# A change to a kernel

A Trainium2 kernel in Tile. Each change is traced through the code before it is run; then its result is given, and at the end why.

## The inputs

From the reference program:

~~~python
D_MODEL = 1024
BATCH = 1
SEQ = 1024
DEPTH = 2
MEM_LEN = 256
N_MIXERS = 4
GROUP_WIDTH = D_MODEL // N_MIXERS
HEAD_DIM = 64
GROUP_HEADS = GROUP_WIDTH // HEAD_DIM
Q_BLOCK = 128
RET_CHUNK = 128
RET_THETA = 10000.0
CONV_WIDTH = 4
LRU_C = 8.0
RWKV_W_RANK = 64
RWKV_A_RANK = 64
RWKV_V_RANK = 32
RWKV_G_RANK = 128
RWKV_GN_EPS = 64e-5
XATTN_HEADS = 4
XATTN_HEAD_DIM = D_MODEL // XATTN_HEADS
D_FF = 4 * D_MODEL
NORM_EPS = 1e-6
FOX_WIDTH = 3 * GROUP_WIDTH + GROUP_HEADS
LRU_WIDTH = 2 * GROUP_WIDTH
RWKV_WIDTH = 3 * GROUP_WIDTH + RWKV_W_RANK + RWKV_A_RANK + RWKV_G_RANK
RET_WIDTH = 4 * GROUP_WIDTH
FOX_OFF = 0
LRU_OFF = FOX_OFF + FOX_WIDTH
RWKV_OFF = LRU_OFF + LRU_WIDTH
RET_OFF = RWKV_OFF + RWKV_WIDTH
IN_WIDTH = RET_OFF + RET_WIDTH
kernel_name = 'hybrid_parallel_heads_decoder'
F32 = jnp.float32
~~~

The reference program's inputs, by name, type and shape:

~~~text
x: float32 [1, 1024, 1024]
mem: float32 [1, 256, 1024]
norm_mix_pre: float32 [2, 1024]
norm_mix_post: float32 [2, 1024]
norm_xa_pre: float32 [2, 1024]
norm_xa_post: float32 [2, 1024]
norm_mem: float32 [2, 1024]
norm_mlp_pre: float32 [2, 1024]
norm_mlp_post: float32 [2, 1024]
w_in: float32 [2, 1024, 3332]
w_out: float32 [2, 1024, 1024]
fox_f_bias: float32 [2, 4]
lru_conv_w: float32 [2, 4, 256]
lru_conv_b: float32 [2, 256]
lru_ra_w: float32 [2, 4, 64, 64]
lru_ra_b: float32 [2, 256]
lru_ri_w: float32 [2, 4, 64, 64]
lru_ri_b: float32 [2, 256]
lru_lambda: float32 [2, 256]
rwkv_mu: float32 [2, 1024]
rwkv_w0: float32 [2, 256]
rwkv_w2: float32 [2, 64, 256]
rwkv_a0: float32 [2, 256]
rwkv_a2: float32 [2, 64, 256]
rwkv_g2: float32 [2, 128, 256]
rwkv_k_k: float32 [2, 256]
rwkv_k_a: float32 [2, 256]
rwkv_r_k: float32 [2, 4, 64]
rwkv_gn_w: float32 [2, 256]
rwkv_gn_b: float32 [2, 256]
rwkv_v0: float32 [1, 256]
rwkv_v1: float32 [1, 256, 32]
rwkv_v2: float32 [1, 32, 256]
ret_gn_w: float32 [2, 256]
xa_wq: float32 [2, 1024, 1024]
xa_wk: float32 [2, 1024, 1024]
xa_wv: float32 [2, 1024, 1024]
xa_wo: float32 [2, 1024, 1024]
mlp_w1: float32 [2, 1024, 4096]
mlp_w2: float32 [2, 4096, 1024]
~~~

## The kernel

This version passes the check below. Parts that the changes do not touch are left out, as marked.

~~~python
from contextlib import ExitStack
from itertools import islice
import concourse.bass as bass
import concourse.tile as tile
from concourse import mybir
F32 = mybir.dt.float32
F32R = mybir.dt.float32r
BF16 = mybir.dt.bfloat16
AF = mybir.ActivationFunctionType
ALU = mybir.AluOpType
AX = mybir.AxisListType
PSUM = bass.MemoryType.PSUM
DRAM = bass.MemoryType.DRAM
D = 1024
S = 1024
MEM = 256
L = 2
G = 256
FF = 4096
EPS = 1e-6
GN_EPS = 64e-5
NT = S // 128
# ... lines 23 to 29 stand in the diff
RN = 1
ER, YT = 2, "ddrr"
DQ = ("sync", "sync", "gpsimd")
N0, N1, LRU_N, RET0, NF = 3, (3, 3, 3, 3), 3, 20, 4
SIDE, N2, RETQ, MEM0, MR = 5, 3, 3, 5, 2
def _pp_layout():
    off = 0
    for name, n in (
        ("mu", 8), ("w0", 2), ("a0", 2), ("k_k", 2), ("k_a", 2), ("r_k", 2), ("v0", 2),
        ("conv_w", 8), ("conv_b", 2), ("ra_b", 2), ("ri_b", 2), ("lam", 2), ("ret_w", 2),
        ("gn_w", 4), ("gn_b", 4), ("f_b", 4),
    ):
# ... lines 42 to 45 left out
def seq(*gens):
    for g in gens:
        yield from g
class Counted:
# ... lines 50 to 53 left out
    def __next__(self):
        next(self.gen)
# ... lines 56 to 65 left out
class Kern:
    def __init__(self, ctx, tc, I, out):
        self.tc = tc
        self.nc = tc.nc
        self.I = I
# ... lines 71 to 73 left out
        self.sm = pool("sm", bufs=2)
        self.big = pool("big", bufs=1)
        self.ps = pool("ps", bufs=1, space=PSUM)
        self.dr = pool("dr", bufs=1, space=DRAM)
        self.n = 0
        self.regctx = None
        self.nb = {"h": 16, "r": 16, "wr": 2, "wh": 5, "wl": 5, "x": 2, "xs": 2, "g": 2}
        self.npb = {"d": 2, "u": 4, "r": 2}
    def nm(self, s):
        self.n += 1
        return f"{s}_{self.n}"
    def open_region(self, name):
        if self.regctx is not None:
            self.regctx.close()
        self.regctx = ExitStack()
        self.reg = self.regctx.enter_context(self.tc.tile_pool(name=self.nm("reg" + name), bufs=1, reuse_waits="tile"))
    def slot(self, tag, shape=(128, 1024), dtype=F32, name="t"):
        return (self.reg if tag == "r" else self.big).tile(list(shape), dtype, name=self.nm(name), tag=tag, bufs=self.nb[tag])
    def psum(self, tag, shape=(128, 512), name="p"):
        full = self.ps.tile([128, 512], F32, name=self.nm(name), tag="ps_" + tag, bufs=self.npb[tag])
        n = 1
        for s in shape[1:]:
            n *= s
        ap = full[0:shape[0], 0:n]
        if len(shape) == 3:
            ap = ap.rearrange("p (a b) -> p a b", a=shape[1])
# ... lines 100 to 107 stand in the diff
        return self.nc.sync.dma_start(out, in_)
    def dma1(self, out, in_):
        return getattr(self.nc, DQ[0]).dma_start(out, in_)
    def dma2(self, out, in_):
        return getattr(self.nc, DQ[1]).dma_start(out, in_)
    def dma3(self, out, in_):
        return getattr(self.nc, DQ[2]).dma_start(out, in_)
    def consts(self):
        nc = self.nc
        self.ident = self.cst.tile([128, 128], F32, name="ident")
        self.dma(self.ident, self.I["ident"])
        self.identb = self.cst.tile([128, 128], BF16, name="identb")
        nc.vector.tensor_copy(self.identb, self.ident)
        self.neghalf = self.cst.tile([128, 16], F32, name="neghalf")
        nc.vector.memset(self.neghalf, -0.5)
    def more_consts(self):
        nc = self.nc
        cm = self.slot("xs", (128, 128), name="cm")
        self.dma(cm, self.I["cmask"])
        self.cmaskb = self.cst.tile([128, 128], BF16, name="cmaskb")
        nc.vector.tensor_copy(self.cmaskb, cm)
        self.pp = self.cst.tile([128, L, NPP], F32, name="pp")
        self.dma(self.pp, self.I["pp"].rearrange("l p n -> p l n"))
        self.pd = self.cst.tile([128, L, 24], F32, name="pd")
# ... lines 132 to 142 left out
        nc.scalar.activation(t, t, AF.Exp, scale=-1.0)
# ... lines 144 to 154 left out
    def split(self, h, lo, src):
        self.nc.scalar.copy(h, src)
        self.nc.vector.tensor_tensor(lo, src, h, ALU.subtract)
    def wunit(self, src, n=1024, tags=("wh", "wl")):
        raw = self.slot("wr", name="wraw")
        self.dma(raw[:, 0:n], src)
        h = self.slot(tags[0], dtype=F32R, name="wh")
        lo = self.slot(tags[1], dtype=F32R, name="wl")
        self.split(h[:, 0:n], lo[:, 0:n], raw[:, 0:n])
        return h, lo
    def mm3(self, ps, wh, wl, xh, xl, first, last):
        mm = self.nc.tensor.matmul
        mm(ps, wh, xl, start=first, stop=False)
        mm(ps, wh, xh, start=False, stop=False)
        mm(ps, wl, xh, start=False, stop=last)
    def dense_fm_y(self, units, hT, evac, groups=()):
        units = list(units)
        n = len(units)
        order = []
        for size in [*groups] + [1] * (n - sum(groups)):
            i = len(order) // 2
            order += [(j, half) for half in (0, 1) for j in range(i, i + size)]
        ws, done = [], 0
        def fetch(to):
            while len(ws) < min(to, n, done + 5):
                ws.append(tuple(w.rearrange("p (k c) -> p k c", k=8) for w in self.wunit(units[len(ws)][1])))
        fetch(1)
        yield
        for i, half in order:
            fetch(i + 4)
            wh, wl = ws[i]
            ps = self.psum("d")
            for k in range(8):
                xh, xl = hT[half][k // 2]
                self.mm3(ps, wh[:, k], wl[:, k], xh[:, k % 2], xl[:, k % 2], k == 0, k == 7)
                if k < 7:
                    yield
            done += half
            evac(units[i][0], half, ps)
            yield
    def mm3m(self, ps, xh, xl, wh, wl, first, last):
        mm = self.nc.tensor.matmul
        mm(ps, xl, wh, start=first, stop=False)
        mm(ps, xh, wh, start=False, stop=False)
        mm(ps, xh, wl, start=False, stop=last)
    def rstd(self, ss, eps=None, k=1, ph=""):
        P = self.nc.gpsimd
        r = self.small([128, k], "rs" + ph, 3)
        if eps is not None:
            P.tensor_scalar(ss, ss, eps, None, ALU.add)
        P.tensor_tensor(r, ss, self.neghalf[:, 0:k], ALU.pow)
        return r
# ... lines 207 to 215 left out
    def scaled(self, x, g, tag="xs"):
        nc = self.nc
        xs = self.slot(tag, name="xsn")
        ss = self.small([128, 1], "ssn", 3)
        nc.scalar.activation(xs, x, AF.Square, scale=D ** -0.5, accum_out=ss)
        r = self.rstd(ss, EPS)
        nc.vector.scalar_tensor_tensor(xs, x, r, g, ALU.mult, ALU.mult)
        return xs
    def turn(self, xs, dst, c0, pst="u"):
        nc = self.nc
        for b in range(2):
            pt = self.psum(pst, (128, 4, 128), "pt")
            for j in range(4):
                k = 4 * b + j
                nc.tensor.transpose(pt[:, j, :], xs[:, k * 128:(k + 1) * 128], self.ident)
            for j in range(2):
                h, lo = dst(2 * b + j)
                self.split(h[:, :, c0:c0 + 128], lo[:, :, c0:c0 + 128], pt[:, 2 * j:2 * j + 2, :])
    def pre_norm(self, x, g, dst, c0):
        self.turn(self.scaled(x, g), dst, c0)
    def post_norm(self, ya, yb, x, g, pst="u"):
        nc = self.nc
        V = nc.vector
        ss = self.small([128, 2], "ssp", 3)
        jk = self.psum(pst, name="junk")
        nc.scalar.activation(jk, ya, AF.Square, scale=D ** -0.5, accum_out=ss[:, 0:1])
        nc.scalar.activation(jk, yb, AF.Square, scale=D ** -0.5, accum_out=ss[:, 1:2])
        s1 = self.small([128, 1], "ssq", 3)
        V.scalar_tensor_tensor(s1, ss[:, 0:1], EPS, ss[:, 1:2], ALU.add, ALU.add)
        r = self.rstd(s1)
        yg = ((ya, slice(0, 512)), (yb, slice(512, 1024)))
        for y, sl in yg:
# ... lines 248 to 269 stand in the diff
                u = self.wunit(w[n, kp], tags=("wh", "wl") if n == 0 else (tw, tw))
                ws[n].append(tuple(t.rearrange("p (k c) -> p k c", k=2) for t in u))
        weights(0)
        yield
        gp = gn = None
        late = []
        def products(ps, n, m, ks, start, stop):
            for k in ks:
                wh, wl = ws[n][k // 2]
                self.mm3m(ps, m[0][:, k], m[1][:, k], wh[:, k % 2], wl[:, k % 2], k == start, k == stop)
                if k != ks[-1]:
                    yield
        def load(tt, i0, i1, m):
            raw = self.slot("wr", (128, 2 * (i1 - i0), 128), name="mraw")
            for i in range(i0, i1):
                self.dma(raw[:, 2 * (i - i0):2 * (i - i0) + 2],
                         src[i][:, :, 128 * tt:128 * tt + 128].rearrange("a p t -> p a t"))
            self.split(m[0][:, 2 * i0:2 * i1], m[1][:, 2 * i0:2 * i1], raw)
        operand = lambda: tuple(self.slot(tw, (128, 8, 128), F32R, name="mt") for _ in range(2))
        for half in range(2):
            ops, y0 = [], []
            if half == 0 and early:
                for j in range(4):
                    ops.append(operand())
                    load(j, 1, 4, ops[j])
                    y0.append(self.psum(pst[0][j]))
# ... lines 296 to 299 left out
                raw = self.slot("wr", (128, 2, 512), name="mraw")
                self.dma(raw, src[0][:, :, 0:512].rearrange("a p t -> p a t"))
                for j in range(4):
                    self.split(ops[j][0][:, 0:2], ops[j][1][:, 0:2], raw[:, :, 128 * j:128 * j + 128])
                    yield from products(y0[j], 0, ops[j], range(2), None, 1)
                    yield
            for n in range(len(y0) // 4, 2):
                for j in range(4):
                    tt = 4 * half + j
                    if n == 0 and half == 0 and first:
                        ops.append(first[j])
                    elif n == 0:
                        ops.append(operand())
                        load(tt, 0, 4, ops[j])
                    elif ws[1] == []:
                        weights(1)
                        gp = self.gain(*gpost)
                        gn = self.gain(*gpre)
                    elif half == 1 and j == 0:
                        next(nxt)
                    ps = self.psum(pst[1] if n else pst[0][j])
                    yield from products(ps, n, ops[j], range(8), 0, 7)
                    if n == 0:
                        y0.append(ps)
                    else:
                        x = self.load_x(xin, tt)
                        self.post_norm(y0[j], ps, x, gp, pst[2])
# ... lines 327 to 335 stand in the diff
        gn = self.gain(0, 0)
        x += [self.load_x(self.xd[0], tt, "r") for tt in range(2, 4)]
        late = []
        for tt in range(NT):
            if tt >= 4:
                x.append(self.load_x(self.xd[0], tt, "r"))
            late.append((self.scaled(x[tt], gn, "r"), tt))
            if tt < 4:
                self.turn_late(late, dst, "h")
            if tt == 1:
                next(nxt)
        self.finish(late, dst, "h", "u", nxt, FIN[0])
    def w_in_fm(self, l, units, hT, dsts):
        nc = self.nc
        W = self.I["w_fm"]
        def evac(m, half, ps):
            st = self.slot("xs", (128, 512), name="spl")
            nc.scalar.activation(st, ps, AF.Copy, scale=0.125 if m in (8, 9) else 1.0)
            self.dma(dsts[m][:, 512 * half:512 * half + 512], st)
        yield from self.dense_fm_y([(m, W[l, m]) for m in units], hT, evac, GRP[0])
    def w_in_tm(self, hT, w, dst, ahead):
        nc = self.nc
        ws = []
        for kp in range(4):
            ws.append(tuple(t.rearrange("p (k c) -> p k c", k=2) for t in self.wunit(w[kp])))
            if kp < ahead:
                yield
        for tt in range(NT):
            half, c0 = tt // 4, (tt % 4) * 128
            ps = self.psum("d")
            for k in range(8):
                xh, xl = hT[half][k // 2]
                wh, wl = ws[k // 2]
# ... lines 369 to 376 left out
    def w_in_vf(self, l, hT, dst):
        nc = self.nc
        W = self.I["w_vf"]
        ws = []
        for k0, n in ((0, 3), (3, 3), (6, 2)):
            h, lo = self.wunit(W[l, :, k0 * 260:(k0 + n) * 260], n * 260)
# ... lines 383 to 385 left out
        for tt in range(NT):
            half, c0 = tt // 4, (tt % 4) * 128
            ps = self.psum("d", (128, 260))
            for k in range(8):
                xh, xl = hT[half][k // 2]
                wh, wl = ws[k]
# ... lines 392 to 398 left out
    def q(self, shape=(128, 2, 256), name="rq", dtype=F32):
        return self.reg.tile(list(shape), dtype, name=self.nm(name), tag="q", bufs=32)
# ... lines 401 to 412 left out
        st.update(halo=halo, M=M, msk=c[:, 0:128], bon=c[:, 128:256],
                  sel=c[0:4, 256:512].rearrange("p (a b) -> p a b", a=2), scm=sc[:, 0:256], m16=sc[:, 256:288],
                  w2a2=w[:, 0:256], g2=w[:, 256:512])
# ... lines 416 to 420 left out
    def rwkv_prep(self, st, qr, o):
        nc = self.nc
        V, A, P, T = nc.vector, nc.scalar, nc.gpsimd, nc.tensor
# ... lines 424 to 428 left out
        R = self.q
        BON = st["bon"]
        o["qr"] = qr
        def shifted(i, E):
            raw = R(name="raw")
# ... lines 434 to 445 left out
        wg = shifted(3, V)
# ... lines 447 to 468 left out
        A.activation(c2(cum), c2(cum), AF.Exp, scale=-1.0)
# ... lines 470 to 513 left out
        AR = [R((128, 4, 2, 64), name="AR") for _ in range(2)]
# ... lines 515 to 528 left out
        o.update(AR=AR)
# ... lines 530 to 550 left out
        X = [R((128, 4, 128), name="X") for _ in range(2)]
# ... lines 552 to 557 left out
        o.update(Aa=Aa, Ar=Ar, X=X, td=td)
# ... lines 559 to 590 left out
    def rwkv_solve(self, st, o):
        nc = self.nc
        V, A, P, T = nc.vector, nc.scalar, nc.gpsimd, nc.tensor
        R = self.q
        Aa, td, qr = o["Aa"], o["td"], o["qr"]
        B = R((32, 2, 16, 16), name="Tb")
# ... lines 597 to 599 left out
        W = [R((128, 2, 2, 2, 64), name="W") for _ in range(2)]
# ... lines 601 to 697 left out
        o.update(Rs=Rs, W=W, AkV=AkV)
        yield
    def rwkv_chain(self, st, o):
        nc = self.nc
        V, A, P, T = nc.vector, nc.scalar, nc.gpsimd, nc.tensor
        AR, Ar, X, Rs, W, AkV, pend = (o[n] for n in ("AR", "Ar", "X", "Rs", "W", "AkV", "pend"))
# ... lines 704 to 736 left out
    def rwkv_out(self, st, o):
        nc = self.nc
        V, A, P, T = nc.vector, nc.scalar, nc.gpsimd, nc.tensor
# ... lines 740 to 747 left out
        sq = o["W"][0].rearrange("p c a h i -> p (c a h) i")
        A.activation(sq, Y3, AF.Square, scale=0.125)
        ss = self.small([128, 8], "lnv", 1)
# ... lines 751 to 768 left out
    def lru(self, l, proj, mixd):
        nc = self.nc
        V, A, P, T = nc.vector, nc.scalar, nc.gpsimd, nc.tensor
# ... lines 772 to 826 left out
    def ret(self, l, tmq, tmv, mixd):
        nc = self.nc
        V, A, P, T = nc.vector, nc.scalar, nc.gpsimd, nc.tensor
        H = lambda shape=(128, 512), name="re": self.q(shape, name)
# ... lines 831 to 842 left out
        hd = lambda ap: ap.rearrange("p (h d) -> p h d", h=4)
# ... lines 844 to 900 left out
        def finish(tt, x, vg, xc, xs, qk):
            if tt % 4 == 0:
                out[0] = [H((128, 512), name="ost") for _ in range(2)]
            ost = out[0]
            y, sg = xs[:, 256:512], xc[:, 256:512]
            ss = self.small([128, 4], "ress", 2)
            V.tensor_reduce(ss, hd(xs[:, 0:256]), AX.X, ALU.add)
            r = self.rstd(ss, EPS, 4, "t")
            V.tensor_tensor(hd(y), hd(y), r.unsqueeze(2).to_broadcast([128, 4, 64]), ALU.mult)
            V.tensor_tensor(y, y, sg, ALU.mult)
            py = self.psum("r", (128, 2, 128))
            for ct in range(2):
                T.transpose(py[:, ct], y[:, 128 * ct:128 * ct + 128], self.ident)
                A.activation(ost[ct][:, (tt % 4) * 128:(tt % 4) * 128 + 128], py[:, ct], AF.Copy,
                             scale=self.half(l, "ret_w", ct))
            if tt % 4 == 3:
                t0 = 512 * (tt // 4)
                for ct in range(2):
                    self.dma2(mixd[3][ct][:, t0:t0 + 512], ost[ct])
        st = {}
        for tt in range(NT + 2):
# ... lines 922 to 929 left out
    def fox_gates(self, l, vfd, cd):
        nc = self.nc
        V, A, P, T = nc.vector, nc.scalar, nc.gpsimd, nc.tensor
        f = self.small([128, 8, 4], "fz", 1)
        for tt in range(NT):
            self.dma(f[:, tt], vfd[tt][:, 256:260])
        o, _ = PP["f_b"]
# ... lines 937 to 939 left out
        A.activation(e, e, AF.Exp, scale=-1.0)
        A.activation(e, e, AF.Ln, bias=1.0)
# ... lines 942 to 961 left out
    def fox(self, l, qkd, vfd, cd, mixd):
        nc = self.nc
        V, A, P, T = nc.vector, nc.scalar, nc.gpsimd, nc.tensor
        n = [0]
        def H(shape=(128, 1024), dtype=F32, name="fo"):
# ... lines 967 to 977 left out
        def load(h):
            ct, rows = h // 2, slice(64 * (h % 2), 64 * (h % 2) + 64)
            lo, hi = slice(0, 64), slice(64, 128)
# ... lines 981 to 1002 left out
        def row_max(h, b):
            q1, q2, k1, k2 = qk[h]
            mc = self.small([128, 4], "fmc", 3)
            for j in range(4):
# ... lines 1007 to 1009 left out
                for bb in range(b + 1):
                    n = min(512, 128 * (qi + 1) - 512 * bb)
                    last = bb == b
# ... lines 1013 to 1029 left out
        def weights(h, b):
            q1, q2, k1, k2 = qk[h]
            pT[h, b] = []
            for kt in range(4 * b + 4):
                p = self.q((128, 512), name="fpt")
                q0 = max(0, 128 * kt - 512 * b)
                ps = self.psum("u", (128, 512))
                diag = kt >= 4 * b
                ks, qs = slice(128 * kt, 128 * kt + 128), slice(512 * b + q0, 512 * b + 512)
                T.matmul(ps[:, q0:512], k1[:, ks], q1[:, qs], start=True, stop=False)
                T.matmul(ps[:, q0:512], k2[0:97, ks], q2[0:97, qs], start=False, stop=not diag)
                if diag:
                    T.matmul(ps[:, q0:q0 + 128], self.cmaskb, self.identb, start=False, stop=True)
                A.activation(p[:, q0:512], ps[:, q0:512], AF.Exp)
                pT[h, b].append(p)
                yield
        def values(h, b):
            p = pT.pop((h, b))
            po = self.psum(FT[1], (128, 4, 65))
            for j in range(4):
                last = 4 * b + j
# ... lines 1051 to 1070 left out
        def pipe(units):
            last = None
            for u in units + [None]:
                yield from alternate(*([weights(*u)] if u else []), *([values(*last)] if last else []))
                last = u
# ... lines 1076 to 1088 left out
    def mem_kv(self, l, kd, vd):
        nc = self.nc
        V, A, P, T = nc.vector, nc.scalar, nc.gpsimd, nc.tensor
# ... lines 1092 to 1100 left out
        ws = [self.wunit(self.I["xa_wk"][l, 0])]
        yield
        ws += [self.wunit(self.I["xa_wk"][l, m]) for m in (1, 2)]
        for m in range(8):
            if m + 3 < 8:
                ws.append(self.wunit(self.I["xa_wk"][l, m + 3]))
            wh, wl = (w.rearrange("p (k c) -> p k c", k=8) for w in ws[m])
            ps = self.psum("d", (128, 256))
            for k in range(8):
                xh, xl = mT[k // 4]
# ... lines 1111 to 1116 left out
        for n in range(2):
            ws = [self.wunit(self.I["xa_wv"][l, n, kp]) for kp in range(4)]
            ws = [tuple(t.rearrange("p (k c) -> p k c", k=2) for t in u) for u in ws]
            for mt in range(2):
                ps = self.psum("d")
                for k in range(8):
                    xh, xl = mT[k // 4]
                    wh, wl = ws[k // 2]
                    sl = slice(128 * mt, 128 * mt + 128)
# ... lines 1126 to 1130 left out
    def xattn(self, l, hT, kv, od, after, first):
        nc = self.nc
        V, A, P, T = nc.vector, nc.scalar, nc.gpsimd, nc.tensor
        q = [None] * 4
        def evac(m, half, ps):
            h = m // 2
            if q[h] is None:
                q[h] = [[self.slot("h", (128, 2, 512), F32R, name="xq") for _ in range(2)] for _ in range(2)]
            qh, ql = (t[:, m % 2] for t in q[h][half])
            A.activation(qh, ps, AF.Copy, scale=1.0 / 16)
            V.scalar_tensor_tensor(ql, ps, 1.0 / 16, qh, ALU.mult, ALU.subtract)
        def memory(h):
            raw = self.slot("wr", (128, 2, 2, 256), name="kvraw")
# ... lines 1144 to 1149 left out
        def scores(h, half, tp, m):
            qh, ql = q[h][half]
            ps = self.psum("u", (128, 2, 256))
            for j in range(2):
                sl = slice(128 * (2 * tp + j), 128 * (2 * tp + j) + 128)
# ... lines 1155 to 1159 left out
            sm = self.small([128, 2], "xsm", 3)
# ... lines 1161 to 1167 left out
        def turn(tp, p, ph, pl):
            pt = self.psum("u", (128, 2, 2, 128))
            for j in range(2):
                for mt in range(2):
                    T.transpose(pt[:, mt, j], p[:, j, 128 * mt:128 * mt + 128], self.ident)
            sl = slice(256 * tp, 256 * tp + 256)
            self.split(ph[:, :, sl], pl[:, :, sl], pt.rearrange("p m j t -> p m (j t)"))
# ... lines 1175 to 1187 left out
        def first_tiles():
            for tt in range(4):
                raw = self.slot("wr", (128, 6, 128), name="mraw")
# ... lines 1191 to 1198 left out
        for _ in range(QPRE + 1):
# ... lines 1200 to 1204 left out
        for k in range(len(steps) + 2):
            n = 8 if k < 8 or k >= 12 else 4
            if k == 12:
                next(after)
            if k == 14:
                for _ in fill:
                    pass
# ... lines 1212 to 1217 left out
            for _ in range(n // 2):
                next(fill, None)
            if 1 <= k <= len(steps):
                h, half, tp = steps[k - 1]
                if tp == 0:
                    pT[h, half] = [self.slot("h", (128, 2, 512), F32R, name="xpT") for _ in range(2)]
                turn(tp, p.pop(k - 1), *pT[h, half])
            if k >= 2 and steps[k - 2][2] == 1:
                h, half, tp = steps[k - 2]
                values(h, half, m[h], *pT.pop((h, half)))
            if k == 15:
# ... lines 1229 to 1289 stand in the diff
        self.xd = [tiles(I["x"])] + [[self.dram([128, D], "x") for _ in range(NT)] for _ in range(3 * L - 1)]
        self.xd.append(tiles(self.out))
        self.open_region("k")
        hT = [None, None]
        first = self.first(0, hT)
        self.first_norm(hT, first[0])
        vfirst = None
        for l in range(L):
            hT, first = self.layer(l, hT, vfirst, *first)
            vfirst = self.vout
        self.regctx.close()
    def first(self, l, hT):
        pj = [self.dram([128, S], "pj") for _ in range(16)]
        return Counted(self.w_in_fm(l, (6, 7, 2, 3, 0, 1, 4, 5, 12, 13, 14, 15, 8, 9, 10, 11), hT, pj)), pj
    def layer(self, l, hT, vfirst, first, pj):
        I = self.I
        mixd = [self.dram([2, 128, S], "mx") for _ in range(4)]
        tq = [self.dram([128, 512], "tq") for _ in range(NT)]
        tv = [self.dram([128, 512], "tv") for _ in range(NT)]
        vf = [self.dram([128, 260], "vf") for _ in range(NT)]
        vout = [self.dram([128, S], "vo") for _ in range(2)]
        self.vout = vout
        self.open_region("m")
        def weave(chains, fill, n):
            while chains:
                chains = [c for c in chains if next(c, self) is not self]
# ... lines 1316 to 1319 left out
        def dense():
# ... lines 1321 to 1352 left out
            for x in fox:
                if x == "mem":
                    break
                for _ in range(MEM0):
                    next(mem)
                    yield
            tail = False
            for i, _ in enumerate(fox):
                yield
                if i % MR == 0 and next(mem, mem) is not mem:
                    yield
                elif i % ER == 0 and tm[1] == 9 and not tail:
                    tail = next(mix) == "wait"
                    yield
            yield from mem
        def ret():
            while tm[0] < RET0 or tm[1] < RETQ:
                yield
            yield from self.ret(l, tq, tv, mixd)
        tm = [0, 0]
        retg = ret()
        kv = [self.dram([128, 4, 256], "kd") for _ in range(2)], [self.dram([128, D], "vd") for _ in range(2)]
        x = self.xd[3 * l:3 * l + 4]
        od = [self.dram([2, 128, S], "xo") for _ in range(4)]
        hX, hM, hN = [None, None], [None, None], [None, None]
# ... lines 1378 to 1384 stand in the diff
            next(first)
        if l == 0:
            self.more_consts()
        st = self.rwkv_setup(l, pj, vout, vfirst, mixd)
        fill = dense()
        oq = [{} for _ in range(4)]
        weave([seq(self.rwkv_prep(st, 0, oq[0]), self.rwkv_solve(st, oq[0]))], fill, N0)
        for i in range(4):
            tm[1] = i
            ch = [seq(self.rwkv_chain(st, oq[i]), self.rwkv_out(st, oq[i]))]
            if i < 3:
                ch.append(seq(self.rwkv_prep(st, i + 1, oq[i + 1]), self.rwkv_solve(st, oq[i + 1])))
# ... lines 1397 to 1399 left out
        for _ in fill:
            pass
        self.open_region("a")
        for _ in seq(mix, xattn, after, mlp):
            pass
        return hN, nxt
def _host(inp):
    import numpy as np
    f = np.float32
    g = {k: np.asarray(v) for k, v in inp.items()}
    A = {}
    A["x"] = np.ascontiguousarray(g["x"][0])
    A["mem"] = np.ascontiguousarray(g["mem"][0])
    A["gains"] = np.stack([g["norm_mix_pre"], g["norm_mix_post"], g["norm_xa_pre"], g["norm_xa_post"],
                           g["norm_mlp_pre"], g["norm_mlp_post"], g["norm_mem"]], axis=1)
    def stat(w):
        l, k, n = w.shape
        return np.ascontiguousarray(
            w.reshape(l, k // 128, 128, n // 128, 128).transpose(0, 3, 2, 1, 4)).reshape(l, n // 128, 128, k)
    def mov(w):
        l, k, n = w.shape
        return np.ascontiguousarray(
            w.reshape(l, k // 256, 2, 128, n // 512, 512).transpose(0, 4, 1, 3, 2, 5)
        ).reshape(l, n // 512, k // 256, 128, 1024)
    w = g["w_in"]
    F, LR, RW, RE = 0, 772, 1284, 2308
    A["w_fm"] = stat(np.concatenate([w[:, :, RW:RW + 1024], w[:, :, 0:512], w[:, :, LR:LR + 512]], axis=2))
    vf = w[:, :, 512:772]
    A["w_vf"] = np.ascontiguousarray(vf.reshape(L, 8, 128, 260).transpose(0, 2, 1, 3)).reshape(L, 128, 2080)
    A["w_ret"] = mov(w[:, :, RE:RE + 1024])
    A["w_out"] = mov(g["w_out"])
    A["xa_wo"] = mov(g["xa_wo"])
    A["xa_wv"] = mov(g["xa_wv"])
# ... lines 1433 to 1439 stand in the diff
    rw[:, :, 256:512] = g["rwkv_g2"]
    rw[1:, :, 512:576] = g["rwkv_v1"].reshape(L - 1, 2, 128, 32).transpose(0, 2, 1, 3).reshape(L - 1, 128, 64)
    rw[1:, 0:32, 576:832] = g["rwkv_v2"]
    A["rw_w"] = rw
    lw = np.zeros((L, 128, 2, 2, 64), f)
    for i, nme in enumerate(("lru_ra_w", "lru_ri_w")):
        for h in range(4):
            ct, o = h // 2, 64 * (h % 2)
            lw[:, o:o + 64, i, ct] = g[nme][:, h]
    A["lru_w"] = lw.reshape(L, 128, 256)
    pp = np.zeros((L, 128, NPP), f)
    def put(name, v, l0=0):
        o, n = PP[name]
        v = np.asarray(v)
        pp[l0:, :, o:o + n] = v.reshape(v.shape[0], n, 128).transpose(0, 2, 1)
# ... lines 1455 to 1457 left out
    put("r_k", g["rwkv_r_k"].reshape(L, 256))
    put("v0", g["rwkv_v0"], 1)
    put("conv_w", g["lru_conv_w"].reshape(L, 1024))
# ... lines 1461 to 1488 left out
    half = 32
# ... lines 1490 to 1501 left out
        ps = slice(64 * (h % 2), 64 * (h % 2) + 64)
# ... lines 1503 to 1519 left out
~~~

## The check

Each version is built for the chip and then run in the instruction-level simulator with its race detector on. The run must end, and the outputs must be finite and agree with the reference within bounds. A version can fail by a data race, a semaphore race, a deadlock, NaN or inf, wrong values, a read of memory that it has not written, or a refusal by the build. The simulator fills memory that was never written with NaN and refuses most reads of bytes that still belong to an earlier tile. Tile gives a tile its slot at its first write; tiles of one tag take their slots in the order in which the code first writes them, while other ready work may be reordered; a deadlock over slots is found when the kernel is built.

## Change 1, to the kernel above

~~~diff
--- before.py
+++ after.py
@@ -23,7 +23,7 @@
 PP = {}
 LAG = 2
 P80 = 80
-FIN = (5, 8, 10, 8)
+FIN = (5, 8, 8, 8)
 GRP = ((3,), (3, 1, 1, 1, 2))
 QPRE = 32
 FT = "uuuu"
@@ -100,8 +100,8 @@
         elif len(shape) == 4:
             ap = ap.rearrange("p (a b c) -> p a b c", a=shape[1], b=shape[2])
         return ap
-    def small(self, shape, tag, bufs=2):
-        return self.sm.tile(list(shape), F32, name=self.nm(tag), tag=tag, bufs=bufs)
+    def small(self, shape, tag, bufs=2, dtype=F32):
+        return self.sm.tile(list(shape), dtype, name=self.nm(tag), tag=tag, bufs=bufs)
     def dram(self, shape, name):
         return self.dr.tile(list(shape), F32, name=self.nm(name), tag=self.nm("d" + name))
     def dma(self, out, in_):
@@ -248,22 +248,24 @@
             V.tensor_tensor(y, y, g[:, sl], ALU.mult)
         for y, sl in yg:
             V.scalar_tensor_tensor(x[:, sl], y, r, x[:, sl], ALU.mult, ALU.add)
-    def turn_late(self, late, dst, tag, pst="u"):
+    def turn_late(self, late, dst, tag, pst="u", turn=None):
         xs, tt = late.pop(0)
+        if turn and tt >= 4:
+            return turn(xs, tt, pst)
         half, c0 = tt // 4, (tt % 4) * 128
         if tt % 4 == 0:
             dst[half] = self.hT_half(tag)
         self.turn(xs, lambda kp: dst[half][kp], c0, pst)
-    def finish(self, late, dst, tag, pst, nxt, n):
+    def finish(self, late, dst, tag, pst, nxt, n, turn=None):
         while late:
             for _ in range(n):
                 next(nxt)
-            self.turn_late(late, dst, tag, pst)
+            self.turn_late(late, dst, tag, pst, turn)
     def load_x(self, xd, tt, tag="x"):
         x = self.slot(tag, name="x")
         self.dma(x, xd[tt])
         return x
-    def out_proj(self, w, src, gpost, gpre, xin, xout, tw, tag, dst, nxt, n_nxt, first=None, early=False, pst=("uuuu", "d", "r")):
+    def out_proj(self, w, src, gpost, gpre, xin, xout, tw, tag, dst, nxt, n_nxt, first=None, early=False, pst=("uuuu", "d", "r"), turn=None):
         ws = [[], []]
         def weights(n):
             for kp in range(4):
@@ -327,9 +329,9 @@
                         self.dma(xout[tt], x)
                         late.append((self.scaled(x, gn), tt))
                     if len(late) > 2 or late and n == 0:
-                        self.turn_late(late, dst, tag, pst[2])
+                        self.turn_late(late, dst, tag, pst[2], turn)
                     yield
-        self.finish(late, dst, tag, pst[2], nxt, n_nxt)
+        self.finish(late, dst, tag, pst[2], nxt, n_nxt, turn)
     def first_norm(self, dst, nxt):
         x = [self.load_x(self.xd[0], tt, "r") for tt in range(2)]
         self.consts()
@@ -1229,61 +1231,311 @@
                 fill = after
             for _ in range(n - n // 2):
                 next(fill, None)
+    def mlp_turn(self, xs, tt, pst, X):
+        V, A, P, T = self.nc.vector, self.nc.scalar, self.nc.gpsimd, self.nc.tensor
+        cs = slice(128 * (tt % 4), 128 * (tt % 4) + 128)
+        if tt == 4:
+            pair = lambda: tuple(self.slot("h", (128, 2, 512), F32R, name="hT") for _ in range(2))
+            X[1] = dict(B22=[pair() for _ in range(2)], T1=[pair() for _ in range(2)],
+                        t2=[self.slot(tag, (128, 2, 512), name="t2") for tag in ("wh", "wl")])
+        x = X[1]
+        pt = []
+        for b in range(2):
+            pt.append(self.psum(pst, (128, 4, 128), "pt"))
+            for j in range(4):
+                k = 4 * b + j
+                T.transpose(pt[b][:, j, :], xs[:, k * 128:(k + 1) * 128], self.ident)
+        t1 = self.slot("x", (128, 4, 128), name="t1")
+        for j in range(2):
+            b12, b22 = (p[:, 2 * j:2 * j + 2, :] for p in pt)
+            h11, l11 = (t[:, :, cs] for t in X[0][j])
+            h, lo = (t[:, :, cs] for t in x["T1"][j])
+            f = t1[:, 2 * j:2 * j + 2]
+            V.tensor_tensor(f, b12, h11, ALU.subtract)
+            P.tensor_tensor(f, f, l11, ALU.subtract)
+            bh, bl = (t[:, :, cs] for t in x["B22"][j])
+            self.split(bh, bl, b22)
+            V.tensor_tensor(x["t2"][j][:, :, cs], b22, f, ALU.subtract)
+            self.split(h, lo, f)
+    def mlp_sums(self, X):
+        V, P = self.nc.vector, self.nc.gpsimd
+        x = X[1]
+        pair = lambda: tuple(self.slot("r", (128, 2, 512), F32R, name="hT") for _ in range(2))
+        for name in ("T2", "T3", "T4"):
+            x[name] = [pair() for _ in range(2)]
+        t3 = [self.slot("r", (128, 2, 512), name="t3") for _ in range(2)]
+        for j in range(2):
+            t2, h11, l11 = x["t2"][j], *X[0][j]
+            self.split(*x["T2"][j], t2)
+            V.tensor_tensor(t3[j], t2, h11, ALU.subtract)
+            P.tensor_tensor(t3[j], t3[j], l11, ALU.subtract)
+        for j in range(2):
+            t2, h21, l21 = x["t2"][j], *X[0][2 + j]
+            V.tensor_tensor(t2, h21, t2, ALU.subtract)
+            P.tensor_tensor(t2, t2, l21, ALU.add)
+        for name, t in (("T3", t3), ("T4", x["t2"])):
+            for j in range(2):
+                self.split(*x[name][j], t[j])
+        return dict(B11=X[0][0:2], B21=X[0][2:4], B22=x["B22"], T1=x["T1"], T2=x["T2"], T3=x["T3"], T4=x["T4"])
     def mlp(self, l, hT, gpost, gpre, xin, xout, dst, nxt):
         nc = self.nc
         V, A, P, T = nc.vector, nc.scalar, nc.gpsimd, nc.tensor
-        acc = []
         last = nxt is None
-        nblk = FF // 512
-        late = []
-        for b in range(nblk):
-            hid = [None] * 4
-            def evac(m, half, ps):
-                if half == 0:
-                    hid[m] = tuple(self.slot("r", dtype=F32R, name="hid") for _ in range(2))
-                hh, ll = hid[m]
-                sl = slice(512 * half, 512 * half + 512)
-                t = self.slot("xs", (128, 2, 512), name="hr")
-                A.activation(t[:, 0], ps, AF.Relu)
-                V.scalar_tensor_tensor(t[:, 1], ps, 0.0, t[:, 0], ALU.max, ALU.mult)
-                self.split(hh[:, sl], ll[:, sl], t[:, 1])
-            yield from self.dense_fm_y([(m, self.I["mlp_w1"][l, 4 * b + m]) for m in range(4)], hT, evac, (4,))
-            if b == 0:
-                acc = [self.slot("r", name="acc") for _ in range(NT)]
-            ws = [self.wunit(self.I["mlp_w2"][l, 4 * b + m]) for m in range(4)]
-            if b == nblk - 1:
+        NG, NK = FF // 256, 4
+        names = ("A11", "A12", "A22", "S1", "S2", "S3", "S4")
+        hd = {i: [self.dram([128, 2, 512], "hd") for _ in range(NG // 2)] for i in names}
+        two = lambda tag, name: self.slot(tag, (128, 2, 512), name=name)
+        W, ops = self.I["mlp_w1"], {}
+        def weights(g):
+            o = ops[g] = {}
+            raw = [self.slot("wr", name="wraw") for _ in range(2)]
+            for i in range(2):
+                self.dma(raw[i], W[l, 2 * g + i])
+            def pair(src):
+                h, lo = (self.slot(t, dtype=F32R, name=t) for t in ("wh", "wl"))
+                self.split(h, lo, src)
+                return [tuple(t[:, 512 * i:512 * i + 512].rearrange("p (k c) -> p k c", k=4) for t in (h, lo)) for i in range(2)]
+            yield
+            o["A11"], o["A12"] = pair(raw[0])
+            yield
+            b = self.slot(("wh", "wl")[g % 2], (128, 2, 512), F32R, name="wb")
+            self.split(b[:, 0], b[:, 1], raw[1][:, 512:1024])
+            o["A22"] = tuple(b[:, i].rearrange("p (k c) -> p k c", k=4) for i in range(2))
+            yield
+            (a11, a12), (a21, a22) = ((r[:, 0:512], r[:, 512:1024]) for r in raw)
+            P.tensor_tensor(a22, a21, a22, ALU.add)
+            P.tensor_tensor(a21, a11, a21, ALU.subtract)
+            P.tensor_tensor(a11, a22, a11, ALU.subtract)
+            P.tensor_tensor(a12, a12, a11, ALU.subtract)
+            yield
+            o["S3"], o["S1"] = pair(raw[1])
+            yield
+            o["S2"], o["S4"] = pair(raw[0])
+            yield
+        def product(g, tag, w, x):
+            (wh, wl), xs = ops[g][w], X[x]
+            ps = self.psum(tag)
+            for k in range(4):
+                xh, xl = xs[k // 2]
+                self.mm3(ps, wh[:, k], wl[:, k], xh[:, k % 2], xl[:, k % 2], k == 0, k == 3)
+                yield
+            return ps
+        gs = {}
+        def p1(g):
+            s = gs[g] = dict(A=two("r", "ma"))
+            ps = yield from product(g, "d", "A11", "B11")
+            A.copy(s["A"][:, 0], ps)
+        sq = lambda c: V.scalar_tensor_tensor(c, c, 0.0, c, ALU.max, ALU.mult)
+        def p2(g):
+            s = gs[g]
+            s["B"] = two("x", "mb")
+            ps = yield from product(g, "d", "A12", "B21")
+            V.tensor_tensor(s["B"][:, 0], ps, s["A"][:, 0], ALU.add)
+            sq(s["B"][:, 0])
+        def group(g, head, wn):
+            if head:
+                yield from p1(g)
+            s = gs[g]
+            s1, u2 = s["A"][:, 0], s["A"][:, 1]
+            next(wn, None)
+            ps = yield from product(g, "u", "S2", "T2")
+            V.tensor_tensor(u2, ps, s1, ALU.add)
+            next(wn, None)
+            if head:
+                yield from p2(g)
+            next(wn, None)
+            tB, tC = s["B"], two("r", "mc")
+            ps = yield from product(g, "u", "S1", "T1")
+            V.tensor_tensor(tC[:, 1], ps, u2, ALU.add)
+            next(wn, None)
+            if g:
+                store(g - 1)
+            ps = yield from product(g, "u", "S3", "T3")
+            A.copy(tC[:, 0], ps)
+            P.tensor_tensor(u2, u2, tC[:, 0], ALU.add)
+            V.tensor_tensor(tC[:, 0], tC[:, 0], tC[:, 1], ALU.add)
+            next(wn, None)
+            ps = yield from product(g, "u", "S4", "B22")
+            V.tensor_tensor(tC[:, 1], ps, tC[:, 1], ALU.add)
+            sq(tC)
+            next(wn, None)
+            ps = yield from product(g, "r", "A22", "T4")
+            V.tensor_tensor(tB[:, 1], ps, u2, ALU.add)
+            sq(tB[:, 1])
+            tD = two("xs", "md")
+            P.tensor_tensor(tD[:, 0], tC[:, 1], tC[:, 0], ALU.add)
+            P.tensor_tensor(tD[:, 1], tD[:, 0], tB[:, 0], ALU.subtract)
+            P.tensor_tensor(tC[:, 1], tB[:, 0], tC[:, 1], ALU.subtract)
+            P.tensor_tensor(s1, tB[:, 1], tD[:, 1], ALU.subtract)
+            s["out"] = dict(A11=tB[:, 0], A12=tB[:, 1], A22=tC[:, 0], S3=tC[:, 1], S1=tD[:, 0], S2=tD[:, 1], S4=s1)
+        def store(g):
+            for i, t in gs.pop(g)["out"].items():
+                self.dma(hd[i][g // 2][:, g % 2], t)
+        wg = [weights(g) for g in range(NG)]
+        next(wg[0])
+        next(wg[0])
+        yield
+        X = dict(B11=hT[0][0:2], B21=hT[0][2:4])
+        for g in range(2):
+            if g:
+                for _ in range(2):
+                    next(wg[1])
+            yield from p1(g)
+            if g == 0:
+                for _ in wg[0]:
+                    pass
+        for g in range(2):
+            yield from p2(g)
+        X.update(self.mlp_sums(hT))
+        W2 = self.I["mlp_w2"]
+        table = (("A11", "B11"), ("A12", "B21"), ("S2", "T2"), ("S1", "T1"), ("S4", "B22"), ("S3", "T3"), ("A22", "T4"))
+        prods = [(kb, i) for kb in range(NK) for i in range(7)]
+        rawA, rawB, opA, opB = {}, {}, {}, {}
+        def load_a(n, u):
+            if n < len(prods):
+                kb, i = prods[n]
+                rawA[n, u] = self.slot("wr", name="araw")
+                self.dma(rawA[n, u], hd[table[i][0]][2 * kb + u].rearrange("p a b -> p (a b)"))
+        def split_a(n, u):
+            if n < len(prods):
+                opA[n, u] = tuple(self.slot(t, dtype=F32R, name="ao") for t in ("wh", "wl"))
+                self.split(*opA[n, u], rawA.pop((n, u)))
+        def load_b(kb, name):
+            if kb < NK:
+                for u in range(2):
+                    t = rawB[kb, name, u] = self.slot("h", name="braw")
+                    self.dma(t, W2[l, kb, ("B11", "B12", "B21", "B22").index(name), u])
+        def split_b(n, u):
+            if n < len(prods):
+                kb, i = prods[n]
+                opB[n, u] = tuple(self.slot("h", dtype=F32R, name="bo") for _ in range(2))
+                self.split(*opB[n, u], rawB[kb, table[i][1], u])
+        def sums(kb, i):
+            r = lambda name, u: rawB[kb, name, u]
+            for u in range(2):
+                if i == 0:
+                    b11, b12, b22 = (r(n, u) for n in ("B11", "B12", "B22"))
+                    P.tensor_tensor(b11, b12, b11, ALU.subtract)
+                    rawB[kb, "T1", u] = b11
+                    t2 = rawB[kb, "T2", u] = self.slot("g", name="t2")
+                    P.tensor_tensor(t2, b22, b11, ALU.subtract)
+                elif i == 1:
+                    t3 = rawB[kb, "T3", u] = r("B12", u)
+                    P.tensor_tensor(t3, r("B22", u), t3, ALU.subtract)
+                elif i == 2:
+                    t4 = rawB[kb, "T4", u] = r("B21", u)
+                    P.tensor_tensor(t4, t4, r("T2", u), ALU.subtract)
+        def ahead(stage):
+            if stage == 0:
+                for u in range(2):
+                    load_a(0, u)
+                load_b(0, "B11")
+                for u in range(2):
+                    split_a(0, u)
+                    load_a(1, u)
+                    split_b(0, u)
+            elif stage == 1:
+                load_b(0, "B21")
+                load_b(0, "B12")
+            elif stage == 2:
+                load_b(0, "B22")
+            yield
+        for _ in wg[1]:
+            pass
+        for g in range(NG):
+            if g + 1 < NG:
+                wn = wg[g + 1] if g else iter(())
+            else:
+                wn = seq(iter((0, 0, 0)), ahead(0), ahead(1), ahead(2))
+            yield from group(g, g > 1, wn)
+            if g and g + 1 < NG:
+                for _ in wn:
+                    pass
+        store(NG - 1)
+        acc = [[two("r", "acc") for _ in range(2)] for _ in table]
+        y = lambda i, j: acc[i][j // 2][:, j % 2]
+        late, gp, gn = [], None, None
+        halves = (slice(0, 512), slice(512, 1024))
+        ssq = {}
+        def part(tt, c, t, pst="d"):
+            if tt not in ssq:
+                ssq[tt] = self.small([128, 2], "ssm", 5)
+            jk = self.psum(pst, name="junk")
+            A.activation(jk, t, AF.Square, scale=D ** -0.5, accum_out=ssq[tt][:, c:c + 1])
+            P.tensor_tensor(t, t, gp[:, halves[c]], ALU.mult)
+        def row(tt, ya, yb):
+            x = self.load_x(xin, tt)
+            ss = ssq[tt]
+            s1 = self.small([128, 1], "ssq", 3)
+            V.scalar_tensor_tensor(s1, ss[:, 0:1], EPS, ss[:, 1:2], ALU.add, ALU.add)
+            r = self.rstd(s1)
+            for t, sl in zip((ya, yb), halves):
+                V.scalar_tensor_tensor(x[:, sl], t, r, x[:, sl], ALU.mult, ALU.add)
+                if last and tt >= NT - 2:
+                    self.dma(xout[tt][:, sl], x[:, sl])
+            if not (last and tt >= NT - 2):
+                self.dma(xout[tt], x)
+            if not last:
+                late.append((self.scaled(x, gn), tt))
+        def tail(i, j):
+            if i == 4:
+                part(j, 0, y(1, j))
+                return
+            if i == 5:
+                part(j, 1, y(4, j))
+                todo = {2: ("r0",), 3: ("r1", "t")}.get(j, ())
+            else:
+                part(4 + j, 1, y(3, j))
+                part(4 + j, 0, y(6, j))
+                todo = (("r2", "t"), ("r3", "t"), ("t", "r4"), ("t", "r5", "n"))[j]
+            for x in todo:
+                if x[0] == "r":
+                    tt = int(x[1])
+                    row(tt, *((y(1, tt), y(4, tt)) if tt < 4 else (y(6, tt - 4), y(3, tt - 4))))
+                elif not last:
+                    if x == "t":
+                        self.turn_late(late, dst, "h", "r")
+                    else:
+                        next(nxt)
+        for n, (kb, i) in enumerate(prods):
+            end = kb == NK - 1
+            sums(kb, i)
+            if i >= 3:
+                load_b(kb + 1, ("B11", "B21", "B12", "B22")[i - 3])
+            if end and i == 3:
                 gp = self.gain(*gpost)
                 gn = None if last else self.gain(*gpre)
-            for tt in range(NT):
-                half, c0 = tt // 4, (tt % 4) * 128
-                for n in range(2):
-                    ps = self.psum("d")
-                    cs = slice(512 * n, 512 * n + 512)
-                    for m in range(4):
-                        hh, ll = hid[m]
-                        wh, wl = ws[m]
-                        sl = slice(128 * tt, 128 * tt + 128)
-                        self.mm3m(ps, hh[:, sl], ll[:, sl], wh[:, cs], wl[:, cs], m == 0, m == 3)
-                    if b == 0:
-                        A.copy(acc[tt][:, cs], ps)
-                    else:
-                        V.tensor_tensor(acc[tt][:, cs], ps, acc[tt][:, cs], ALU.add)
-                if b == nblk - 1:
-                    x = self.load_x(xin, tt)
-                    self.post_norm(acc[tt][:, 0:512], acc[tt][:, 512:1024], x, gp)
-                    if last and tt == NT - 1:
-                        for cs in (slice(0, 512), slice(512, 1024)):
-                            self.dma(xout[tt][:, cs], x[:, cs])
-                    else:
-                        self.dma(xout[tt], x)
-                    if not last:
-                        late.append((self.scaled(x, gn), tt))
-                        if tt >= LAG:
-                            self.turn_late(late, dst, "h")
-                        if tt == 5:
-                            next(nxt)
+            if end:
+                for to, of in ((), ((1, 0),), ((2, 0),), ((3, 2),), ((4, 3),), ((6, 2),), ((3, 5), (6, 5)))[i]:
+                    for k in range(2):
+                        P.tensor_tensor(acc[to][k], acc[to][k], acc[of][k], ALU.add)
+            banks = [self.psum("u" if n % 2 else "ddrr"[j]) for j in range(4)]
+            for j in range(4):
+                if j < 2:
+                    split_a(n + 1, j)
+                    load_a(n + 2, j)
+                else:
+                    split_b(n + 1, j - 2)
+                ps = banks[j]
+                for k in range(4):
+                    ah, al = (t[:, 512 * (k % 2) + 128 * j:512 * (k % 2) + 128 * j + 128] for t in opA[n, k // 2])
+                    bh, bl = (t[:, 512 * (k % 2):512 * (k % 2) + 512] for t in opB[n, k // 2])
+                    self.mm3m(ps, ah, al, bh, bl, k == 0, k == 3)
+                    yield
+                if kb == 0:
+                    A.copy(y(i, j), ps)
+                else:
+                    V.tensor_tensor(y(i, j), ps, y(i, j), ALU.add)
+                if end and i >= 4:
+                    tail(i, j)
+            for u in range(2):
+                del opA[n, u], opB[n, u]
+        for tt in (6, 7):
+            if late:
+                self.turn_late(late, dst, "h", "r")
+            row(tt, y(6, tt - 4), y(3, tt - 4))
         if not last:
-            self.finish(late, dst, "h", "u", nxt, FIN[3])
+            self.finish(late, dst, "h", "r", nxt, FIN[3])
     def run(self, nl=L, upto=99):
         I = self.I
         tiles = lambda ap: [ap[128 * t:128 * t + 128] for t in range(NT)]
@@ -1378,7 +1630,8 @@
         nxt = None if l == L - 1 else self.first(l + 1, hN)
         mlp = self.mlp(l, hM, (l, 5), None if l == L - 1 else (l + 1, 0), x[2], x[3], hN, nxt and nxt[0])
         tiles = []
-        after = self.out_proj(I["xa_wo"][l], od, (l, 3), (l, 4), x[1], x[2], "r", "h", hM, mlp, FIN[2], tiles)
+        after = self.out_proj(I["xa_wo"][l], od, (l, 3), (l, 4), x[1], x[2], "r", "h", hM, mlp, FIN[2], tiles,
+                              turn=lambda xs, tt, pst: self.mlp_turn(xs, tt, pst, hM))
         xattn = self.xattn(l, hX, kv, od, after, tiles)
         mix = self.out_proj(I["w_out"][l], mixd, (l, 1), (l, 2), x[0], x[1], "h", "r", hX, xattn, FIN[1], early=True, pst=(YT, "u", "u"))
         while first.n < P80:
@@ -1433,7 +1686,8 @@
     A["xa_wk"] = stat(g["xa_wk"])
     A["xa_wq"] = stat(g["xa_wq"])
     A["mlp_w1"] = stat(g["mlp_w1"])
-    A["mlp_w2"] = np.ascontiguousarray(g["mlp_w2"]).reshape(L, 32, 128, 1024)
+    A["mlp_w2"] = np.ascontiguousarray(
+        g["mlp_w2"].reshape(L, 4, 2, 2, 2, 128, 2, 512).transpose(0, 1, 4, 6, 2, 5, 3, 7)).reshape(L, 4, 4, 2, 128, 1024)
     rw = np.zeros((L, 128, 1024), f)
     rw[:, 0:64, 0:256] = g["rwkv_w2"]
     rw[:, 64:128, 0:256] = g["rwkv_a2"]
~~~

### Trace

1. Hunks in order.
- `FIN[2]` goes from 10 to 8.
- `small` gains `dtype`.
- `turn_late`, `finish` and `out_proj` gain a `turn` hook for tt >= 4.
- `mlp_turn` is new: tags "h", "wh", "wl", "x" and PSUM "r".
- `mlp_sums` is new, with 14 tiles of tag "r".
- `mlp` is rewritten as a seven-product scheme: DRAM tiles `hd`; tags "wr", "wh", "wl", "r", "x", "xs", "h", "g"; PSUM "d", "u", "r".
- The `after` call passes the hook.
- `_host` reshapes `mlp_w2` to [L,4,4,2,128,1024].

2. Is the algebra right? `weights` forms S1 = A21+A22 in `a22`, S3 = A11-A21 in `a21`, S2 = S1-A11 in `a11`, and S4 = A12-S2 in `a12`. `mlp_turn` forms T1 = B12-B11 and t2 = B22-T1. `mlp_sums` forms t3 = t2-B11 = B22-B12, then B21-t2, the negative of the usual T4. `group` adds A22·T4, so C21 = P1+P6+P7+A22·(B21-T2), which is right. C12 = P1+P6+P5+P3 and C22 = P1+P6+P7+P5 also match. The algebra closes.

3. Does `mlp` read `hT[1]` before it is finished? In `out_proj`, half 1, n=1, j=0 calls `next(nxt)` once, which stops at the bare `yield` after two steps of `wg[0]`. After tt=7, `late` holds two entries, so `finish` gives 8+8 = 16 resumes. Each product yields 4 times: resumes 1-4 are p1(0), 5-8 are p1(1), 9-12 are p2(0), 13-16 are p2(1). Resume 17 calls `mlp_sums`, after the turn of tt=7. The constant 8 fits exactly. B11 and B21 come from `hT[0]`, complete since tt=3. This closes.

4. Tag "h", 16 slots. `hM[0]` takes 8, B22 takes 4, T1 takes 4: 16. In group 15, `ahead(0)` runs after the S1·T1 product and needs 2+4 slots, against 8 (B11, B21) plus 4 (T1) released. `ahead(1)` adds 4, and `ahead(2)` adds 2 after the B22 product. In the second layer product, 8 raws plus 4+4 operands give 16. `load_b(kb+1, "B11")` at i=3 reuses the T1 slots, split during i=2. B21 at i=4 follows the split of B22 during i=3, and so on. It closes.

5. Tag "r", 16 slots. `mlp_sums` has T2, T3, T4 at 4 each plus t3 at 2, and A(0), A(1) make 16. In group 1, A(0), C(0), A(1), C(1) plus 12 make 16 before `store(0)`. Later `acc` takes 14. This closes. Tag "x", 2 slots: B(g-1) and B(g) are the most live at once, since `store(g-1)` follows `p2(g)` but precedes B(g+1). It closes too.

6. Tags "wh" and "wl", 5 slots each by `self.nb`, which no hunk changes. Tiles by first write:
- `out_proj` `ws[0]`: 4 "wh", released after half 1, n=0.
- First `next(mlp)`: `o["A11"], o["A12"] = pair(raw[0])` for g=0, 1 "wh" and 1 "wl".
- `mlp_turn` at tt=4: `t2=[self.slot(tag, ...) for tag in ("wh", "wl")]`, so t2[0] takes 1 "wh" and t2[1] 1 "wl". Their last readers are in `mlp_sums`.
- Resume 5, after p1(0): `for _ in wg[0]: pass`. It makes `b = self.slot(("wh", "wl")[g % 2] ...)`, "wh" for g=0; then S3/S1, 1 each; then S2/S4, 1 each.
- Same resume, g=1: two `next(wg[1])` make A11/A12 of g=1, 1 each.

7. How many "wh" tiles are live at that last write? A11/A12(0), wb(0), S3/S1(0), S2/S4(0) and t2[0] make 5. A11/A12(1) is a sixth. The "wl" side has A(0), S3(0), S2(0), t2[1], A(1) = 5 and fits.

8. Can one of the five be released first?
- A11/A12(0) is last read by `p2(0)` (A12·B21). Its `self.psum("d")` tile comes after p1(1)'s "d" tile in code order, so its first write may not pass p1(1)'s. p1(1) reads A11(1), the sixth tile.
- t2[0] is last read by `split(*x["T4"][j], ...)`, and in `mlp_sums` T2, T3 and T4 are "r" tiles, first written after A(1), also "r". A(1) is written by `A.copy(s["A"][:, 0], ps)` from p1(1)'s product, so it waits on A11(1).
- wb(0), S3/S1(0), S2/S4(0) are read in `group(0)`, where they multiply T4, T3/T1 and S2·T2/S4·B22. The readers with T2, T3, T4 need the "r" tiles that queue behind A(1). S2/S4(0) is read with T2; S3/S1(0) with T3; wb(0) with T4. None can finish.

9. Could reordering of ready work break the cycle? The splits of wb(0), S3/S1(0), S2/S4(0) precede A11(1) in "wh" code order, so A11(1) cannot be written ahead of them. t2[0] is first written at the turn of tt=4, earlier still. Every order inside the tag keeps those five in front. The "wr" slots do not help: raw(0) is released by its splits, so raw(1) can load, but its split has no destination.

10. Is the count softened later? Before group 0, `for _ in wg[1]: pass` gives wb(0), S3(0), S2(0), S3(1), S2(1) = 5 "wh", and 2+3 = 5 "wl". That fits only because A(0), A(1) and t2 are gone by then. At step 7's point A(0) and t2 are both still held.

11. Remaining places. `mlp_w2` is read as `[l, kb, block, u]` of [128,1024], matching a transpose to (kb, K half, N half, u, p, k, c), with index order B11, B12, B21, B22. Tag "g": T2 is last read at i=2, before the gains at i=3. GpSimd operands are all SBUF tiles, and the Trainium skill's PSUM page bars GpSimd only from PSUM.

12. Forecast: values, indices and the other tags hold, but tag "wh" needs six live tiles with five slots. Each holder's release depends on p1(1), which needs the sixth. The cycle exists on every schedule, in layer 0 already, and should be found while slots are allocated at build.

Verdict before the run: it deadlocks (chance of passing: 7 in 100).

### Result

The version deadlocked.

~~~text
DeadlockException: Deadlock detected!
Tile braw_2329_11693 (needed by I-11694, InstDMACopy from kernel.py::108) is waiting for a slot of tag 'h' of pool 'big' (bufs=16); all of that tag's slots are held by hT_1786_8847, hT_1787_8848, hT_1788_8849, hT_1789_8850, hT_1790_8851, hT_1791_8852, hT_1792_8853, hT_1793_8854, hT_1970_9315, hT_1971_9316, hT_1972_9317, hT_1973_9318, hT_1974_9319, hT_1975_9320, hT_1976_9321, hT_1977_9322.
Tile wraw_2044_9686 (needed by I-9688, InstDMACopy from kernel.py::108) is waiting for a slot of tag 'wr' of pool 'big' (bufs=2); all of that tag's slots are held by wraw_2002_9452, wraw_2003_9453.
Tile wh_2004_9456 (needed by I-9458, InstTensorCopy from kernel.py::156) is waiting for a slot of tag 'wh' of pool 'big' (bufs=5); all of that tag's slots are held by t2_1978_9323, wb_1997_9437, wh_1941_9170, wh_1998_9444, wh_2000_9448.
If the tiles on a line above must be live at the same time, raise bufs= for their tag or give some of them another tag.
  line 1770, in kernel: with tile.TileContext(nc) as tc, ExitStack() as ctx:
~~~

## Trying a fix

Steps 6 to 8 found this: `wh_2004` is A11/A12(1), the sixth "wh" tile; `wh_1941` is A11/A12(0), held for `p2(0)`, which the code puts after `p1(1)`. The "h" and "wr" lines queue behind it. `p2(0)` must precede `p1(1)`.

~~~diff
--- before.py
+++ after.py
@@ -1385,5 +1385,4 @@
                 for _ in wg[0]:
                     pass
-        for g in range(2):
             yield from p2(g)
         X.update(self.mlp_sums(hT))
~~~

With order p1(0), p2(0), p1(1), p2(1), A11/A12(0) is free before A11/A12(1) is split; "wh" and "wl" peak at five. The sixteen resumes before `mlp_sums` stay. B(0) is first written at resume 9, between the "x" tiles `t1` of tt=6 and tt=7, and B(1) after both, so two slots suffice. p2(0) reads only finished `hT[0]`. Later groups and the tail recount within their slots; a hidden fault or a value error there remains possible. Chance of passing: 82 in 100.

The patched version passed the check.

The run confirms that the order p1(0), p2(0), p1(1), p2(1) builds and passes; the patched version was not run on a chip. The patch cures the cycle and keeps the whole scheme. It gives up having the A11/A12(1) split and `p1(1)` ahead of `p2(0)`. "`p2(0)` must precede `p1(1)`" is too strong: another tag with room for t2[0], or a sixth "wh" slot, would also break this cycle.

## Why change 1 failed

The rule is Tile's: one tag's tiles get slots in the order in which the code first writes them, as the stated check says, and a slot returns only after its tile's last use. Before the change `dense_fm_y` fetched only up to `done + 5` units, so at most five were unfinished, and `mlp` kept no other "wh" tile, such as t2[0], across those products.

On a chip. The build stops while the instructions are being ordered, so no program exists and nothing reaches a chip.

The trace in hindsight. The forecast was right. Steps 6 to 8 decided it: five "wh" holders, a sixth tile for g=1, and no release before `p1(1)`. Step 9 also holds: reordering of ready work did not break the cycle. The later claims on "h", "r" and "x" in steps 4 and 5 are not contradicted: the patched version keeps those allocations, moves only the order of the early products, and passes. Step 4 takes the eight tiles of `hM[0]` from `hT_half` and step 11 takes the tag of the gains from `gain`, and both bodies are left out; the deciding steps 6 to 8 rest on printed lines.

To carry over. When a change hoists one stage of two loop trips ahead of the next stage, count the live tiles of each tag at every first write in the moved stretch. Where the slots are full, ask whether at least one holder's last use can finish without waiting, directly or through the order of another tag, for work that needs the new tile.
